# A change to a kernel

A Trainium2 kernel in raw Bass. Each change is traced through the code before it is run; then its result is given, and at the end why.

## The inputs

From the reference program:

~~~python
D_MODEL = 2048
BATCH = 1
SEQ = 256
DEPTH = 1
ATTN_WIDTH = D_MODEL // 2
ATTN_HEAD_DIM = 128
N_ATTN_HEADS = ATTN_WIDTH // ATTN_HEAD_DIM
SSM_WIDTH = D_MODEL - ATTN_WIDTH
SSM_HEAD_DIM = 64
N_SSM_HEADS = SSM_WIDTH // SSM_HEAD_DIM
N_SSM_GROUPS = 2
SSM_HEADS_PER_GROUP = N_SSM_HEADS // N_SSM_GROUPS
D_STATE = 128
SSM_CONV = 4
SSM_CHUNK = 256
SSM_CONV_CH = SSM_WIDTH + 2 * N_SSM_GROUPS * D_STATE
MOBA_BLOCK = 256
MOBA_TOPK = 3
MOBA_Q_CHUNK = 32
REL_BUCKETS = 32
REL_MAX_DIST = 128
FFN_DIM = 5632
FFN_CONV = 3
IN_COLS = 3 * ATTN_WIDTH + 2 * SSM_WIDTH + 2 * N_SSM_GROUPS * D_STATE + N_SSM_HEADS
EPS = 1e-6
GRID_W = 64
MEM_LEN = 256
NA_HEADS = 8
NA_HEAD_DIM = 128
NA_WIDTH = NA_HEADS * NA_HEAD_DIM
NA_ROWS_MAX = 8
NA_COLS = 16
MLA_HEADS = 8
MLA_Q_RANK = 512
MLA_KV_RANK = 256
MLA_NOPE_DIM = 128
MLA_ROPE_DIM = 64
MLA_V_DIM = 128
MLA_QK_DIM = MLA_NOPE_DIM + MLA_ROPE_DIM
MLA_WIDTH = MLA_HEADS * MLA_V_DIM
ROPE_THETA = 10000.0
Q_BLOCK = 128
X_HEADS = 4
def setup_inputs(seed=0):
    out = dict(first_inputs(seed))
    for name, value in second_inputs(seed + 1).items():
        if name != "x":
            out[name + "_2"] = value
    return out
def setup_inputs(seed=0):
    import zlib
    import numpy as np
    out = dict(_drawn_inputs(seed))
    spreads = {}
    factors = {'norm_mix_g': 2.761,
     'conv_ssm_b': 8.0,
     'd_skip': 4.111,
     'ssm_norm_g': 3.47,
     'norm_ffn_g': 3.278,
     'conv_ffn_b': 8.0,
     'ln_mix_2': 2.926,
     'q_norm_2': 8.0,
     'kv_norm_2': 4.916,
     'na_out_norm_2': 5.122,
     'mla_out_norm_2': 5.479,
     'ln_mem_2': 8.0,
     'mem_norm_2': 8.0,
     'ln_ffn_2': 5.037,
     'final_norm_2': 2.789}
    for name, (base, spread) in spreads.items():
        noise = np.random.default_rng([zlib.crc32(name.encode()), seed]).standard_normal(out[name].shape)
        drawn = base * np.exp(spread * noise) if base else spread * noise
        out[name] = __import__('jax').numpy.asarray(drawn.astype(out[name].dtype))
    for name, factor in factors.items():
        out[name] = (out[name] * factor).astype(out[name].dtype)
    return out
~~~

## The kernel

This version passes the check below. Parts that the changes do not touch are left out, as marked.

~~~python
from contextlib import ExitStack
import numpy as np
import concourse.bass as bass
from concourse import mybir
F32 = mybir.dt.float32
F32R = mybir.dt.float32r
I32 = mybir.dt.int32
ALU = mybir.AluOpType
ACT = mybir.ActivationFunctionType
AX_X = mybir.AxisListType.X
P = 128
D = 2048
S = 256
# ... lines 14 to 16 left out
MASKED = -3.0e38
# ... lines 18 to 21 left out
HD = 128
NH = 8
XH = 4
STATE_HEADS = 16
# ... lines 26 to 32 stand in the diff
for _name, _n in STREAM:
    T0[_name] = _t
# ... lines 35 to 41 stand in the diff
for _name, _n in GROUPS:
    G0[_name] = _g
# ... lines 44 to 46 left out
VEC = [("c", 16), ("b_ada", 96), ("mix_g", 16), ("attn_g", 8), ("ssm_g", 8), ("cs_w", 48),
# ... lines 48 to 54 left out
NVEC = _v
# ... lines 56 to 81 left out
NORM_GROUPS = dict(NORMS)
AL_XO = _a
def al_before(name):
    if name == "xo":
        return AL0["lnffn"]
    return AL0[name] + (4 if name == "lnffn" else 0)
def tmp_at(first):
# ... lines 89 to 95 stand in the diff
            return ctx.enter_context(nc.sbuf_tensor(name, shape, dt))
        def sem(name):
            return ctx.enter_context(nc.semaphore(name))
# ... lines 99 to 101 left out
        res = sb("res", [P, 16, S])
        a_hi = sb("a_hi", [P, 16, S], F32R)
        a_lo = sb("a_lo", [P, 16, S], F32R)
        arena = sb("arena", [P, 15 * 1024])
        work = sb("work", [P, 4096])
        rstd = sb("rstd", [P, 3 * S])
        vec = sb("vec", [P, NVEC])
        con = sb("con", [P, NCONST])
# ... lines 110 to 115 stand in the diff
            return arena[:, a:a + chunks * S].rearrange("p (c t) -> p c t", t=S)
        hidden = arena[:, 0:FC * S].rearrange("p (c t) -> p c t", t=S)
        ada_acc = arena[:, 11264:13312]
        ada_ring = arena[:, 13312:15360].rearrange("p (s n) -> p s n", s=2)
        q_r, k_r = region(0), region(1)
        v_r = arena[:, 4096:6144].rearrange("p (t n) -> p t n", t=2)
        xs_r, z_r, bc_r = region(3), region(4), region(5, 4)
        xtok = arena[:, 2048:4096].rearrange("p (t n) -> p t n", t=2)
        ckv_r, qn_r, kn_r = region(3), region(4), region(5)
# ... lines 125 to 130 stand in the diff
        logit = work[:, 1024:2048].rearrange("p (r n) -> p r n", r=2)
        prob = work[:, 2048:3072].rearrange("p (r n) -> p r n", r=2)
        probT = work[:, 3072:4096].rearrange("p (r n) -> p r n", r=2)
        conv = work[:, 0:2048].rearrange("p (r c t) -> p r c t", r=2, t=S)
        decay = work[:, 0:768].rearrange("p (r n) -> p r n", r=2)
        mix_m = work[:, 768:1536].rearrange("p (r n) -> p r n", r=2)
# ... lines 137 to 143 stand in the diff
        half_used = sem("half_used")
        evac = [sem("evac0"), sem("evac1")]
        evac_b = sem("evac_b")
        ones_ready = sem("ones_ready")
        ada_used, ada_summed, mod_ready = sem("ada_used"), sem("ada_summed"), sem("mod_ready")
        dve_step = sem("dve_step")
        sq_ready, sq_used, sum_done = sem("sq_ready"), sem("sq_used"), sem("sum_done")
        tmp_ready, ah_ready, al_ready = sem("tmp_ready"), sem("ah_ready"), sem("al_ready")
        res_ready = sem("res_ready")
        hid_ready, hs_ready, hl_ready = sem("hid_ready"), sem("hs_ready"), sem("hl_ready")
        silu_ready = sem("silu_ready")
        scr_stored, rel_landed = sem("scr_stored"), sem("rel_landed")
        rel_ps, rel_row = sem("rel_ps"), sem("rel_row")
# ... lines 157 to 163 stand in the diff
                                                sem("o_ready"), sem("o_evac"))
        c_ready = sem("c_ready")
        dt_exp, dt_done = sem("dt_exp"), sem("dt_done")
        xt_ready, xt_copied, gram_ready, gram_masked = (sem("xt_ready"), sem("xt_copied"),
                                                        sem("gram_ready"), sem("gram_masked"))
        seg_ready, seg_summed, decay_ready, m_ready, y_ready, y_done = (
            sem("seg_ready"), sem("seg_summed"), sem("decay_ready"), sem("m_ready"),
            sem("y_ready"), sem("y_done"))
# ... lines 172 to 178 left out
        def acc(G):
            return ps[:, 2 * (G % 2):2 * (G % 2) + 2, :].rearrange("p b (c t) -> p (b c) t", t=S)
        def acc_tok(G):
# ... lines 182 to 187 stand in the diff
            def stream_tile(t, slot, first=False):
# ... lines 189 to 215 stand in the diff
                    stream_tile(g * 4 + (93 + s), (93 + s) % 4)
            for t in range(93 + 4 * turns, TILES):
                stream_tile(t, t % 4)
            for q in range(4):
                sp.wait_ge(out_ready, q + 1)
# ... lines 221 to 236 left out
        def _(act):
            def hi(h, base):
                n = base if h is None else h + base
                tile_slot = (base // 2) % 4
                count = 16 * (base // 8 + 1)
                act.wait_ge(raw_landed[tile_slot], count if h is None else h * 2 + count)
                if h is not None or base >= SLOTS:
                    act.wait_ge(half_used, n - SLOTS + 1)
                act.copy(w_hi[:, base % 4],
                         raw[:, tile_slot, (base % 2) * HALF:(base % 2 + 1) * HALF]).then_inc(hi_ready, 1)
            def his(base, n, h=None):
                for i in range(n):
                    hi(h, base + i)
            def squares(name, source, ready):
                for q, (_, c, n, _, _) in enumerate(quads_of(NORM_GROUPS[name])):
                    ready(q)
                    k = SQ0[name] + q
                    if k >= 2:
                        act.wait_ge(sq_used, k - 1)
                    act.activation(sq[:, k % 2, 0:n * S].rearrange("p (c t) -> p c t", t=S), source(c, n),
                                   ACT.Square).then_inc(sq_ready, 1)
# ... lines 258 to 273 left out
            def evac_copy(G, dst):
                act.copy(dst, acc(G)).then_inc(evac[G % 2], 1)
# ... lines 276 to 296 stand in the diff
                    act.wait_ge(spill[G % 2], 16 * (G // 2))
# ... lines 298 to 316 stand in the diff
                group_done(H0["win"] + 8 * g)
# ... lines 318 to 329 left out
                elif g - 1 in (8, 9):
                    j = g - 1 - 8
                    act.activation(z_r[:, 4 * j:4 * j + 4, :], acc(G), ACT.Silu).then_inc(evac[G % 2], 1)
                else:
                    act.wait_ge(evac[G % 2], G // 2 + 1)
# ... lines 335 to 341 stand in the diff
                    for qt in range(2):
                        src = bass.AP(rel_dram.tensor, h * P * REL + S - 1 - P * qt, [[REL - 1, P], [1, S]])
                        act.dma_start(slot[:, qt * S:(qt + 1) * S], src).then_inc(bias_landed[u % 2], 16)
                else:
                    for qt in range(2):
                        for a in range(2):
                            off = (7 * h + 3 - 2 * qt - a) * GRID * NA_W + GRID - 1
                            src = bass.AP(rpb_dram.tensor, off,
                                          [[NA_W - 1, GRID], [GRID * NA_W, 4], [1, GRID]])
# ... lines 351 to 357 stand in the diff
                def exp(u):
                    act.wait_ge(max_ready, u + 1)
                    src = logit[:, u % 2, :] if biased else ps[:, 4 + u % 2, :]
                    for qt in range(2):
                        ins = act.activation(prob[:, u % 2, qt * S:(qt + 1) * S], src[:, qt * S:(qt + 1) * S],
                                             ACT.Exp, bias=small[:, 4 * (u % 2) + qt:4 * (u % 2) + qt + 1],
                                             scale=1.0 if biased else scale,
# ... lines 365 to 368 left out
                def copies(u):
                    act.wait_ge(pt_ready, u + 1)
                    act.copy(probT[:, u % 2, :], ps[:, 6 + u % 2, :]).then_inc(pt_copied, 1)
# ... lines 372 to 405 stand in the diff
                return q_r[:, c:c + n, :] if c < 8 else z_r[:, c - 8:c - 8 + n, :]
            def residual_ready(name):
                def wait(q):
# ... lines 409 to 412 left out
                    else:
# ... lines 414 to 420 stand in the diff
            his(H0["up"], 4)
            norm("ffn", lambda c, n: res[:, c:c + n, :], residual_ready("wout"), H0["up"])
            his(H0["up"] + 4, 4)
            def ffn_silu(par, G, i=None):
                act.wait_ge(evac[G % 2], G // 2 + 1 if i is None else i + (G // 2 + 1))
# ... lines 426 to 441 left out
            def down(name):
# ... lines 443 to 452 left out
                for n in range(2, 22):
                    act.wait_ge(half_used, base + 4 * (n - 1))
# ... lines 455 to 457 left out
            his(H0["win2"], 4)
# ... lines 459 to 487 stand in the diff
            issued = 4
            for i, (used, dst) in enumerate(dsts):
# ... lines 490 to 497 left out
                else:
                    if i == 2:
                        act.wait_ge(tmp_ready, tmp_at(al_before("qkv")) + 2)
                    act.copy(dst, acc(G)).then_inc(evac[G % 2], 1)
# ... lines 502 to 516 stand in the diff
                act.dma_start(vx_r[:, :, 512 * j:512 * j + 512], v_dram[j].rearrange("p (t n) -> p t n", t=2))\
                   .then_inc(reload_done, 16)
# ... lines 519 to 561 left out
        def _(pe):
            def wait_half(n):
                pe.wait_ge(hi_ready, n)
                pe.wait_ge(lo_ready, n)
            def half_T(slot, out4, c0, first, last, chunks=4, inc=True):
                for k in range(2):
                    for f in range(chunks):
                        w = slice(k * 512 + f * P, k * 512 + (f + 1) * P)
                        o = out4[:, f, :]
                        pe.matmul(o, w_hi[:, slot, w], a_hi[:, c0 + k, :], start=first and k == 0 and f % 2 == 0,
                                  stop=False, skip_group_check=True)
                        pe.matmul(o, w_hi[:, slot, w], a_lo[:, c0 + k, :], start=False, stop=False,
                                  skip_group_check=True)
                        mm = pe.matmul(o, w_lo[:, slot, w], a_hi[:, c0 + k, :], start=False,
                                       stop=last and k == 1, skip_group_check=True)
                mm.then_inc(half_used, 1)
            def half_N(slot, out2, c0, first, last, width=512):
                for k in range(2):
                    for t in range(2):
                        w = slice(k * 512, k * 512 + width)
                        a = slice(t * P, (t + 1) * P)
                        pe.matmul(out2[:, t, 0:width], a_hi[:, c0 + k, a], w_hi[:, slot, w],
                                  start=first and k == 0, stop=False, skip_group_check=True)
                        pe.matmul(out2[:, t, 0:width], a_lo[:, c0 + k, a], w_hi[:, slot, w],
                                  start=False, stop=False, skip_group_check=True)
                        mm = pe.matmul(out2[:, t, 0:width], a_hi[:, c0 + k, a], w_lo[:, slot, w],
                                       start=False, stop=last and k == 1, skip_group_check=True)
                mm.then_inc(half_used, 1)
            def al_quad(k):
                pe.wait_ge(al_ready, k)
            def group(kind, G, h0, al=None, i=None, chunks=4):
                n = G // 2
                pe.wait_ge(evac[G % 2], n if i is None else i + n) if (i is not None or n) else None
                for s in range(8):
                    wait_half(h0 + s + 1 if i is None else i * 16 + (h0 + s + 1))
                    if al is not None and s % 2 == 0:
                        al_quad(al + s // 2 + 1)
                    if kind == "T":
                        half_T((h0 + s) % 4, acc(G), 2 * s, s == 0, s == 7, chunks)
                    else:
                        half_N((h0 + s) % 4, acc_tok(G), 2 * s, s == 0, s == 7)
            def groups(kind, name, a, b, al=None):
                G, h = G0[name], H0[name]
                if al is not None:
                    group(kind, G + a, h + 8 * a, al)
                    a += 1
                if (b - a) // 2 >= 2:
                    n = (b - a) // 2
                    with pe.Fori(0, n) as i:
                        group(kind, G + a, h + 8 * a, i=i)
                        group(kind, G + a + 1, h + 8 * a + 8, i=i)
                    a += 2 * n
                for g in range(a, b):
                    group(kind, G + g, h + 8 * g)
            def sums(name):
                for q, (g, _, n, start, stop) in enumerate(quads_of(NORM_GROUPS[name])):
                    k = SQ0[name] + q
                    pe.wait_ge(sq_ready, k + 1)
                    for j in range(n):
                        mm = pe.matmul(ps[:, 4 + g // 2, (g % 2) * S:(g % 2) * S + S], ones[:, :],
# ... lines 622 to 624 left out
            def ada_sum(s):
# ... lines 626 to 628 left out
                for c in range(16):
                    mm = pe.matmul(ps[:, 7, c:c + 1], ada_acc[:, c * P:(c + 1) * P], ones[:, 0:1],
                                   start=True, stop=True, skip_group_check=True)
                mm.then_inc(ada_summed, 1)
            ident = const("ident")
# ... lines 634 to 645 stand in the diff
            ada_sum(2)
            groups("N", "win", 4, 6)
            groups("T", "win", 6, 8)
            ada_sum(3)
            groups("T", "win", 8, 11)
# ... lines 651 to 653 left out
            for t in range(2):
                for k in range(16):
# ... lines 656 to 662 left out
                    mm = pe.matmul(o, a_hi[:, k, a], w_lo[:, h % 4, w], start=False, stop=k == 15,
# ... lines 664 to 670 stand in the diff
                    h = u - u0
                    if u >= 2:
                        pe.wait_ge(exp_done, u - 1)
                    for qt in range(2):
                        o = ps[:, 4 + u % 2, qt * S:(qt + 1) * S]
                        a = slice(qt * P, (qt + 1) * P)
                        for c in range(chunks):
                            mm = pe.matmul(o, q_of(h, c)[:, a], k_of(h, c), start=c == 0,
                                           stop=c == chunks - 1 and rope is None, skip_group_check=True)
                        if rope is not None:
                            lo, qr, kr = rope(h)
                            mm = pe.matmul(o, qr[lo:lo + 64, a], kr[lo:lo + 64, :], start=False, stop=True,
                                           skip_group_check=True)
                    mm.then_inc(s_ready, 1)
                def turn(u):
# ... lines 686 to 691 stand in the diff
                                              prob[:, u % 2, qt * S + kt * P:qt * S + (kt + 1) * P], ident)
                    mm.then_inc(pt_ready, 1)
# ... lines 694 to 703 stand in the diff
                                           start=kt == 0, stop=kt == 1, skip_group_check=True)
                    mm.then_inc(o_ready, 1)
                scores(u0)
# ... lines 707 to 731 stand in the diff
                pe.matmul(ps[:, 4 + g, S:S + P], bc_r[:, g, P:S], bc_r[:, 2 + g, P:S], start=True,
                          stop=True, skip_group_check=True).then_inc(gram_ready, 1)
            tri, after = const("tri"), const("after")
            def segment(h):
                pe.wait_ge(seg_ready, h + 1)
# ... lines 737 to 743 stand in the diff
                pe.matmul(o[:, P:S], ones[:, :], r[:, S:S + P], start=False, stop=True,
# ... lines 745 to 747 left out
            def state_out(h):
                pe.wait_ge(m_ready, h + 1)
                c, lo = h // 2, 64 * (h % 2)
                if h == 0:
# ... lines 752 to 758 stand in the diff
                pe.matmul(o[:, P:S], xtok[:, 1, w], m[:, S:S + P], start=False, stop=True,
                          skip_group_check=True).then_inc(y_ready, 1)
            segment(0)
# ... lines 762 to 767 stand in the diff
            groups("T", "wout", 0, 4, al=al_before("mixin"))
            ada_sum(5)
            sums("ffn")
            groups("T", "up", 0, 22, al=al_before("ffn"))
            def down(name, hs0):
# ... lines 773 to 794 left out
            sums("fin")
# ... lines 796 to 803 stand in the diff
                G = G0["uq"] + g
                pe.wait_ge(evac[G % 2], G // 2)
# ... lines 806 to 822 left out
            pe.wait_ge(evac[(G + 1) % 2], (G + 1) // 2)
            for j, c in enumerate([0, 1, 2, 3, 6]):
                if j:
                    pe.wait_ge(rot_done, j)
# ... lines 827 to 833 stand in the diff
            pe.wait_ge(o_evac, 24)
            groups("T", "wout2", 0, 4, al=al_before("mixin2"))
            sums("lnmem")
            groups("T", "xq", 0, 4, al=al_before("lnmem"))
# ... lines 838 to 841 left out
            attention("x", lambda h, c: qx_r[:, 4 * h + c, :], lambda h, c: kx_r[:, 4 * h + c, :], vx_r,
                      chunks=4)
            pe.wait_ge(o_evac, 28)
            groups("T", "xo", 0, 4, al=al_before("xo"))
            sums("lnffn")
            groups("T", "gu", 0, 22, al=al_before("lnffn"))
# ... lines 848 to 851 left out
        def _(dve):
            steps = [0]
            def link(ins):
                steps[0] += 1
                ins.then_inc(dve_step, 1)
# ... lines 857 to 860 left out
            def ada_unit(u):
                s, k4 = u // 4, u % 4
                if k4 == 0 and s:
                    dve.wait_ge(ada_summed, s)
                for i in range(8):
                    n = 8 * u + i
                    dve.wait_ge(ada_landed[i % 2], 16 * (n // 2 + 1))
                    k, part = 4 * k4 + i // 2, i % 2
                    a = ada_acc[:, part * 1024:(part + 1) * 1024]
                    ck = small[:, 16 + k:17 + k]
                    if k == 0:
                        ins = dve.tensor_scalar(a, ada_ring[:, i % 2], ck, None, ALU.mult)
                    else:
                        dve.wait_ge(ada_used, n - 1)
                        ins = dve.scalar_tensor_tensor(out=a, in0=ada_ring[:, i % 2], scalar=ck, in1=a,
                                                       op0=ALU.mult, op1=ALU.add)
                    ins.then_inc(ada_used, 1)
# ... lines 878 to 980 left out
            def convolve(dst, src, w, b, taps, signal, extra=None):
# ... lines 982 to 984 left out
                for shift in range(1, taps):
                    settle(extra)
                    for c in range(4):
                        ins = dve.scalar_tensor_tensor(out=dst[:, c, shift:S], in0=src[:, c, 0:S - shift],
# ... lines 989 to 1000 left out
            def attention(kind, scale):
# ... lines 1002 to 1037 left out
                front(u0)
                for u in range(u0, u0 + n):
# ... lines 1040 to 1053 stand in the diff
            for u in range(8):
# ... lines 1055 to 1073 left out
            for t in range(2):
                ins = dve.tensor_tensor(dts[:, 0, 16 * t:16 * t + 16], acc_tok(G)[:, t, 0:16],
# ... lines 1076 to 1121 left out
            def mixing(h):
# ... lines 1123 to 1125 left out
                for t, (a, b) in enumerate([(0, S), (S, S + P)]):
                    ins = dve.scalar_tensor_tensor(out=mix_m[:, h % 2, a:b], in0=decay[:, h % 2, a:b],
                                                   scalar=dts[:, 10, 16 * t + h:16 * t + h + 1],
                                                   in1=gram[:, h // 8, a:b], op0=ALU.mult, op1=ALU.mult)
                ins.then_inc(m_ready, 1)
            def gate_y(c):
# ... lines 1132 to 1138 stand in the diff
            seg(1)
            for h in range(STATE_HEADS):
# ... lines 1141 to 1149 left out
            residual_groups("wout", gate=2, between=lambda g: ada_unit(20 + g))
# ... lines 1151 to 1182 left out
            down("down", 0, gate=5)
# ... lines 1184 to 1192 stand in the diff
            for j, c in enumerate([0, 1, 2, 3, 6]):
# ... lines 1194 to 1196 left out
                link(dve.tensor_tensor(ckv_r[:, c, :], ckv_r[:, c, :], const("cos"), ALU.mult))
# ... lines 1198 to 1204 stand in the diff
                 lambda c: col("na_g", c) if c < 8 else col("mla_g", c - 8))
# ... lines 1206 to 1234 left out
def _tiles(w, cols=512, chunks=4):
    k, n = w.shape
    w = w.reshape(k // (P * chunks), chunks, P, n // cols, cols)
    return w.transpose(3, 0, 2, 1, 4).reshape(-1, P, chunks * cols)
# ... lines 1239 to 1243 left out
    both = np.stack([gate.reshape(k, -1, 256), value.reshape(k, -1, 256)], axis=2)
# ... lines 1245 to 1250 left out
    after = (p[:, None] > p[None, :]).astype(np.float32)
# ... lines 1252 to 1270 left out
    onehot = np.zeros((32, 512), np.float32)
    onehot[bucket, np.arange(S)] = 1.0
    return consts, onehot
def _layout(a):
    w_in = a["w_in"][0]
# ... lines 1276 to 1278 left out
    rope = w_in2[:, 3840:3904]
    w_in2 = np.concatenate([w_in2[:, 0:3840], rope, rope, rope, rope], axis=1)
    uq = a["w_uq_2"][0].reshape(512, NH, 192)
    uq = np.concatenate([uq[:, :, 0:128].reshape(512, -1), uq[:, :, 128:].reshape(512, -1)], axis=1)
    ukv = a["w_ukv_2"][0].reshape(256, NH, 256)
    ukv = np.concatenate([ukv[:, :, 0:128].reshape(256, -1), ukv[:, :, 128:].reshape(256, -1)], axis=1)
# ... lines 1285 to 1291 stand in the diff
        _down_tiles(a["w_down_2"][0])])
# ... lines 1293 to 1308 left out
    vecs = np.concatenate([parts[n] for n, _ in VEC], axis=1)
    assert vecs.shape == (P, NVEC)
    turned = lambda x: x[0].T.reshape(16, P, S).transpose(1, 0, 2)
    consts, onehot = _constants()
# ... lines 1313 to 1315 left out
def kernel(**inputs):
# ... lines 1317 to 1322 left out
    out = nc.dram_tensor("out", [P, 16, S], F32, kind="ExternalOutput").ap()
# ... lines 1324 to 1329 stand in the diff
    return got.transpose(1, 0, 2).reshape(D, S).T.reshape(1, S, D)
~~~

## The check

Each version is built for the chip and then run in the instruction-level simulator with its race detector on. The run must end, and the outputs must be finite and agree with the reference within bounds. A version can fail by a data race, a semaphore race, a deadlock, NaN or inf, wrong values, a read of memory that it has not written, or a refusal by the build. The simulator fills memory that was never written with NaN and refuses most reads of bytes that still belong to an earlier tile.

## Change 1, to the kernel above

~~~diff
--- before.py
+++ after.py
@@ -26,7 +26,7 @@
 REL = 512
 NA_W = 127
 GRID = 64
-STREAM = [("xk", 16), ("xv", 16), ("win", 44), ("dt", 1), ("wout", 16), ("up", 88), ("down", 44),
+STREAM = [("xk", 16), ("win", 44), ("dt", 1), ("xv", 16), ("wout", 16), ("up", 88), ("down", 44),
           ("win2", 32), ("uq", 3), ("ukv", 2), ("wout2", 16), ("xq", 16), ("xo", 16), ("gu", 88),
           ("down2", 44)]
 T0, _t = {}, 0
@@ -35,7 +35,7 @@
     _t += _n
 TILES = _t
 H0 = {k: 2 * v for k, v in T0.items()}
-GROUPS = [("xk", 4), ("xv", 4), ("win", 11), ("dt", 1), ("wout", 4), ("up", 22), ("down", 2),
+GROUPS = [("xk", 4), ("win", 11), ("dt", 1), ("xv", 4), ("wout", 4), ("up", 22), ("down", 2),
           ("win2", 8), ("uq", 3), ("ukv", 4), ("wout2", 4), ("xq", 4), ("xo", 4), ("gu", 22),
           ("down2", 2)]
 G0, _g = {}, 0
@@ -89,7 +89,7 @@
     return first if first < al_before("lnffn") else first - 4
 HEADS = {"moba": 0, "na": 8, "mla": 16, "x": 24}
 def block_program(nc, stream, ada, xT, memT, vecs, consts, onehot, relb, rpb, out, rel_dram,
-                  rpb_dram, k_dram, v_dram):
+                  rpb_dram, k_dram, v_dram, mh_dram, ml_dram):
     ctx = ExitStack()
     with ctx:
         def sb(name, shape, dt=F32):
@@ -110,6 +110,7 @@
         ones = sb("ones", [P, P])
         mod = sb("mod", [P, 6, 16])
         small = sb("small", [P, 64])
+        stage_v = sb("stage_v", [P, 1024])
         dts = sb("dts", [P, 12, 32])
         def region(r, chunks=8, at=0):
             a = r * 2048 + at * S
@@ -125,6 +126,8 @@
         v2_r = arena[:, 12288:14336].rearrange("p (t n) -> p t n", t=2)
         qx_r, kx_r = region(0, 16), region(2, 16)
         vx_r = arena[:, 8192:12288].rearrange("p (t n) -> p t n", t=2)
+        tab_hot, tab_rel = arena[0:32, 6144:6656], arena[0:32, 6656:6664]
+        tab_row, tab_rpb = arena[0:8, 6784:6784 + REL], arena[0:56, 7296:7296 + P]
         sq = work[:, 0:2048].rearrange("p (r n) -> p r n", r=2)
         tmp = work[:, 2048:4096].rearrange("p (r n) -> p r n", r=2)
         bias = work[:, 0:1024].rearrange("p (r n) -> p r n", r=2)
@@ -137,7 +140,8 @@
         seg_in = work[:, 1536:2304].rearrange("p (r n) -> p r n", r=2)
         gram = work[:, 2304:3072].rearrange("p (g n) -> p g n", g=2)
         ps = ctx.enter_context(nc.psum_tensor("ps", [P, 8, 512], F32))
-        s_const, s_vec, s_res, s_mem = sem("s_const"), sem("s_vec"), sem("s_res"), sem("s_mem")
+        s_const, s_vec, s_res = sem("s_const"), sem("s_vec"), sem("s_res")
+        s_mem = [sem(f"s_mem{q}") for q in range(4)]
         raw_landed = [sem(f"raw_landed{i}") for i in range(RAW)]
         ada_landed = [sem(f"ada_landed{i}") for i in range(2)]
         hi_ready, lo_ready = sem("hi_ready"), sem("lo_ready")
@@ -157,7 +161,8 @@
         rpb_zero, rpb_in = sem("rpb_zero"), sem("rpb_in")
         bias_landed = [sem("bias_landed0"), sem("bias_landed1")]
         spill = [sem("spill0"), sem("spill1")]
-        reload_done = sem("reload_done")
+        spill_v, reload_done = sem("spill_v"), sem("reload_done")
+        mem_stored, mem_back = sem("mem_stored"), sem("mem_back")
         s_ready, max_ready, exp_done, p_ready = (sem("s_ready"), sem("max_ready"),
                                                  sem("exp_done"), sem("p_ready"))
         pt_ready, pt_copied, o_ready, o_evac = (sem("pt_ready"), sem("pt_copied"),
@@ -182,6 +187,12 @@
             return ps[:, 2 * (G % 2):2 * (G % 2) + 2, :]
         def acc_b(c):
             return ps[:, 4 + 2 * c:6 + 2 * c, :].rearrange("p b (c t) -> p (b c) t", t=S)
+        def head_out(u, chunks):
+            if chunks == 1:
+                return ps[:, 6 + u % 2:7 + u % 2, 0:S]
+            return acc(u)[:, 0:chunks, :]
+        def head_state(c):
+            return ps[:, 4, (c % 2) * S:(c % 2) * S + S]
         block = ctx.enter_context(nc.Block())
         @block.sync
         def _(sp):
@@ -189,27 +200,41 @@
                 if not first:
                     sp.wait_ge(lo_ready, t * 2 - 2 * RAW + 2)
                 sp.dma_start(raw[:, slot], stream[t]).then_inc(raw_landed[slot], 16)
-            def ada_unit(u, first=False):
-                for i in range(8):
+            def ada_rows(u, pair, first=False):
+                for i in (2 * pair, 2 * pair + 1):
                     if not (first and i < 2):
                         sp.wait_ge(ada_used, u * 8 + (i - 1))
                     sp.dma_start(ada_ring[:, i % 2], ada[u * 8 + i]).then_inc(ada_landed[i % 2], 16)
-            sp.dma_start(res[:, :, :], xT).then_inc(s_res, 16)
-            sp.dma_start(vec[:, :], vecs).then_inc(s_vec, 16)
-            sp.dma_start(region(0, 16), memT).then_inc(s_mem, 16)
+            for q in range(4):
+                sp.dma_start(region(0, 16)[:, 4 * q:4 * q + 4, :], memT[:, 4 * q:4 * q + 4, :])\
+                  .then_inc(s_mem[q], 16)
+                if q == 1:
+                    sp.dma_start(vec[:, :], vecs).then_inc(s_vec, 16)
             for t in range(4):
                 stream_tile(t, t, True)
-            ada_unit(0, True)
-            with sp.Fori(1, 19) as g:
+            sp.dma_start(res[:, :, :], xT).then_inc(s_res, 16)
+            for u in range(2):
+                for pair in range(4):
+                    ada_rows(u, pair, u == 0)
+            with sp.Fori(1, 4) as g:
                 for s in range(4):
                     stream_tile(g * 4 + s, s)
-                ada_unit(g)
-            stream_tile(76, 0)
-            ada_unit(19)
+                    for pair in range(2):
+                        ada_rows(g * 2 + s // 2, 2 * (s % 2) + pair)
+            with sp.Fori(4, 15) as g:
+                for s in range(4):
+                    stream_tile(g * 4 + s, s)
+                    ada_rows(g + 4, s)
+            stream_tile(60, 0)
+            for pair in range(4):
+                ada_rows(19, pair)
+            with sp.Fori(0, 4) as g:
+                for s in range(4):
+                    stream_tile(g * 4 + (61 + s), (61 + s) % 4)
             with sp.Fori(0, 4) as g:
                 for s in range(4):
                     stream_tile(g * 4 + (77 + s), (77 + s) % 4)
-                ada_unit(g + 20)
+                    ada_rows(g + 20, s)
             turns = (TILES - 93) // 4
             with sp.Fori(0, turns) as g:
                 for s in range(4):
@@ -276,21 +301,23 @@
             def group_done(halves):
                 act.wait_ge(half_used, halves)
             act.dma_start(con[:, :], consts).then_inc(s_const, 16)
-            act.dma_start(work[0:32, 2048:2560], onehot).then_inc(rel_landed, 16)
-            act.dma_start(work[0:32, 2560:2568], relb).then_inc(rel_landed, 16)
+            act.dma_start(tab_hot, onehot).then_inc(rel_landed, 16)
+            act.dma_start(tab_rel, relb).then_inc(rel_landed, 16)
             act.wait_ge(rpb_zero, 1)
-            act.dma_start(work[0:56, 3328 + 48:3328 + 79], rpb).then_inc(rpb_in, 16)
+            act.dma_start(tab_rpb[:, 48:79], rpb).then_inc(rpb_in, 16)
             act.wait_ge(s_vec, 16)
             act.activation(small[:, 16:32], col("c", 0, 16), ACT.Silu).then_inc(c_ready, 1)
             his(0, 4)
-            act.wait_ge(s_mem, 16)
-            squares("mem", lambda c, n: region(0, 16)[:, c:c + n, :], lambda q: None)
+            squares("mem", lambda c, n: region(0, 16)[:, c:c + n, :], lambda q: act.wait_ge(s_mem[q], 16))
             act.wait_ge(rel_row, 1)
-            act.dma_start(rel_dram, work[0:8, 2568:2568 + REL].unsqueeze(1).broadcast_to([8, P, REL])).then_inc(scr_stored, 16)
+            act.dma_start(rel_dram, tab_row.unsqueeze(1).broadcast_to([8, P, REL])).then_inc(scr_stored, 16)
             act.wait_ge(rpb_in, 16)
-            act.dma_start(rpb_dram, work[0:56, 3328:3328 + NA_W].unsqueeze(1).broadcast_to([56, GRID, NA_W])).then_inc(scr_stored, 16)
+            act.dma_start(rpb_dram, tab_rpb[:, 0:NA_W].unsqueeze(1).broadcast_to([56, GRID, NA_W])).then_inc(scr_stored, 16)
             split_high(0, [(c, n) for _, c, n, _, _ in quads_of(NORM_GROUPS["mem"])], 0)
             his(4, 4)
+            act.wait_ge(al_ready, 4)
+            act.dma_start(mh_dram, a_hi[:, :, :].bitcast(F32)).then_inc(mem_stored, 16)
+            act.dma_start(ml_dram, a_lo[:, :, :].bitcast(F32)).then_inc(mem_stored, 16)
             stage = [arena[:, 4096:5120], arena[:, 5120:6144]]
             def spill_group(G, dst):
                 if G >= 2:
@@ -298,19 +325,21 @@
                 act.copy(stage[G % 2], acc_tok(G).rearrange("p b n -> p (b n)")).then_inc(evac[G % 2], 1)
                 act.wait_ge(evac[G % 2], G // 2 + 1)
                 act.dma_start(dst, stage[G % 2]).then_inc(spill[G % 2], 16)
-            for G in range(1, 8):
+            for G in range(1, 4):
                 his(8 * G, 4)
                 group_done(8 * G)
-                spill_group(G - 1, k_dram[G - 1] if G - 1 < 4 else v_dram[G - 5])
+                spill_group(G - 1, k_dram[G - 1])
                 his(8 * G + 4, 4)
             his(H0["win"], 4)
             group_done(H0["win"])
-            spill_group(7, v_dram[3])
+            spill_group(3, k_dram[3])
             act.wait_ge(s_res, 16)
+            act.wait_ge(mem_stored, 32)
             norm("mix", lambda c, n: res[:, c:c + n, :], lambda q: None, H0["win"])
             his(H0["win"] + 4, 4)
-            act.wait_ge(spill[0], 64)
-            act.wait_ge(spill[1], 64)
+            act.wait_ge(scr_stored, 32)
+            act.wait_ge(spill[0], 32)
+            act.wait_ge(spill[1], 32)
             for g in range(1, 12):
                 last = g == 11
                 his(H0["win"] + 8 * g, 2 if last else 4)
@@ -335,7 +364,19 @@
                     act.activation(bc_r[:, :, :], conv[:, 0], ACT.Silu).then_inc(silu_ready, 1)
                 if not last:
                     his(H0["win"] + 8 * g + 4, 4)
-            his(H0["wout"], 2)
+            his(H0["xv"], 4)
+            def xv_group_out(j):
+                G = G0["xv"] + j
+                group_done(H0["xv"] + 8 * j + 8)
+                if j:
+                    act.wait_ge(spill_v, 16 * j)
+                act.copy(stage_v[:, :], acc_tok(G).rearrange("p b n -> p (b n)")).then_inc(evac[G % 2], 1)
+                act.wait_ge(evac[G % 2], G // 2 + 1)
+                act.dma_start(v_dram[j], stage_v[:, :]).then_inc(spill_v, 16)
+            def xv_step(n):
+                if n >= 9 and n % 8 == 1:
+                    xv_group_out(n // 8 - 1)
+                hi(None, H0["xv"] + n + 4)
             def load_bias(u, kind, h):
                 slot = bias[:, u % 2, :]
                 if kind == "moba":
@@ -351,7 +392,7 @@
                             dst = slot[a * GRID:(a + 1) * GRID, qt * S:(qt + 1) * S]
                             act.dma_start(dst.rearrange("p (r c) -> p r c", c=GRID), src)\
                                .then_inc(bias_landed[u % 2], 16)
-            def attention(kind, dst, scale, chunks=1):
+            def attention(kind, dst, scale, chunks=1, beside=None):
                 u0 = HEADS[kind]
                 n = XH if kind == "x" else NH
                 biased = kind in ("moba", "na")
@@ -372,34 +413,40 @@
                 def output(u):
                     act.wait_ge(o_ready, u + 1)
                     h = u - u0
-                    act.copy(dst[:, h * chunks:(h + 1) * chunks, :],
-                             ps[:, 2 * (u % 2):2 * (u % 2) + 2, :].rearrange("p b (c t) -> p (b c) t", t=S)
-                             [:, 0:chunks, :]).then_inc(o_evac, 1)
+                    act.copy(dst[:, h * chunks:(h + 1) * chunks, :], head_out(u, chunks)).then_inc(o_evac, 1)
                 exp(u0)
                 for u in range(u0, u0 + n):
                     if u + 1 < u0 + n:
                         exp(u + 1)
+                    if beside is not None:
+                        beside(2 * (u - u0))
                     copies(u)
+                    if beside is not None:
+                        beside(2 * (u - u0) + 1)
                     if u > u0:
                         output(u - 1)
                 output(u0 + n - 1)
-            act.wait_ge(scr_stored, 32)
             act.wait_ge(silu_ready, 3)
             load_bias(0, "moba", 0)
             load_bias(1, "moba", 1)
-            attention("moba", q_r, HD ** -0.5)
+            act.wait_ge(half_used, H0["xv"])
+            act.dma_start(a_hi[:, :, :].bitcast(F32), mh_dram).then_inc(mem_back, 16)
+            act.dma_start(a_lo[:, :, :].bitcast(F32), ml_dram).then_inc(mem_back, 16)
+            attention("moba", q_r, HD ** -0.5, beside=xv_step)
             act.wait_ge(dt_done, 1)
             act.activation(dts[:, 2, :], dts[:, 1, :], ACT.Exp)
             act.activation(dts[:, 3, 0:16], col("alog", 0, 16), ACT.Exp).then_inc(dt_exp, 1)
             for tt in range(2):
                 for hf in range(2):
                     act.wait_ge(xt_ready, 2 * tt + hf + 1)
-                    act.copy(xtok[:, tt, hf * 512:(hf + 1) * 512], ps[:, 2 * tt + hf, :]).then_inc(xt_copied, 1)
+                    act.copy(xtok[:, tt, hf * 512:(hf + 1) * 512], ps[:, 4 + 2 * tt + hf, :]).then_inc(xt_copied, 1)
             for h in range(STATE_HEADS):
                 act.wait_ge(seg_summed, h + 1)
                 if h >= 2:
                     act.wait_ge(m_ready, h - 1)
                 act.activation(decay[:, h % 2, :], ps[:, 6 + h % 2, 0:384], ACT.Exp).then_inc(decay_ready, 1)
+                xv_step(16 + h)
+            xv_group_out(3)
             def mixin_ready(q):
                 act.wait_ge(y_done, 8)
             def mixin_source(c, n):
@@ -414,7 +461,6 @@
                         G = G0[name] + q
                         act.wait_ge(evac[G % 2], G // 2 + 1)
                 return wait
-            his(H0["wout"] + 2, 2)
             norm("mixin", mixin_source, mixin_ready, H0["wout"])
             his(H0["wout"] + 4, 4)
             his(H0["wout"] + 8, 24)
@@ -459,29 +505,36 @@
             norm("fin", lambda c, n: res[:, c:c + n, :], residual_ready("down"), 0)
             norm("lnmix", lambda c, n: res[:, c:c + n, :], residual_ready("fin"), H0["win2"])
             his(H0["win2"] + 4, 4)
-            for g in range(1, 9):
-                if g < 8:
-                    his(H0["win2"] + 8 * g, 4)
-                else:
-                    his(H0["uq"], 2)
+            for g in range(1, 7):
+                his(H0["win2"] + 8 * g, 4)
                 group_done(H0["win2"] + 8 * g)
                 G = G0["win2"] + g - 1
                 if g - 1 < 4:
                     evac_copy(G, region(0, 16)[:, 4 * (g - 1):4 * g, :])
-                elif g - 1 < 6:
+                else:
                     j = g - 1 - 4
                     act.copy(v_r[:, :, 512 * j:512 * j + 512], acc_tok(G)).then_inc(evac[G % 2], 1)
-                elif g - 1 == 6:
-                    evac_copy(G, ckv_r[:, 0:4, :])
-                else:
-                    act.copy(ckv_r[:, 4:7, :], acc(G)[:, 0:3, :]).then_inc(evac[G % 2], 1)
-                if g < 8:
+                if g < 6:
                     his(H0["win2"] + 8 * g + 4, 4)
+            def win2_step(n):
+                if n == 9:
+                    group_done(H0["win2"] + 56)
+                    evac_copy(G0["win2"] + 6, ckv_r[:, 0:4, :])
+                hi(None, H0["win2"] + 48 + n + 4)
+            act.wait_ge(al_ready, al_before("lnmix") + 4)
+            load_bias(8, "na", 0)
+            load_bias(9, "na", 1)
+            attention("na", q_r, HD ** -0.5, beside=win2_step)
+            G = G0["win2"] + 7
+            group_done(H0["win2"] + 64)
+            act.copy(ckv_r[:, 4:7, :], acc(G)[:, 0:3, :]).then_inc(evac[G % 2], 1)
+            act.wait_ge(exp_done, 16)
+            act.wait_ge(pt_copied, 16)
+            act.wait_ge(o_evac, 16)
             def ckv_ready(q):
                 G = G0["win2"] + 6 + q
                 act.wait_ge(evac[G % 2], G // 2 + 1)
             norm("qkv", lambda c, n: ckv_r[:, c:c + n, :], ckv_ready, H0["uq"])
-            his(H0["uq"] + 2, 2)
             lat = H0["uq"]
             dsts = [(2, qn_r[:, 0:4, :]), (4, qn_r[:, 4:8, :]), (6, ckv_r[:, 0:4, :]),
                     (7, kn_r[:, 0:4, :]), (8, kn_r[:, 4:8, :]), (9, 0), (10, 1)]
@@ -502,15 +555,12 @@
             if issued < 14:
                 his(lat + issued, 14 - issued)
             act.wait_ge(al_ready, al_before("qkv") + 2)
-            load_bias(8, "na", 0)
-            load_bias(9, "na", 1)
-            attention("na", q_r, HD ** -0.5)
             attention("mla", qn_r, 192 ** -0.5)
             def mixin2_source(c, n):
                 return q_r[:, c:c + n, :] if c < 8 else qn_r[:, c - 8:c - 8 + n, :]
             norm("mixin2", mixin2_source, lambda q: act.wait_ge(o_evac, 16 if q < 2 else 24), H0["wout2"])
             act.wait_ge(al_ready, al_before("mixin2") + 4)
-            act.wait_ge(spill[0], 64)
+            act.wait_ge(spill_v, 64)
             for j in range(4):
                 act.dma_start(kx_r[:, 4 * j:4 * j + 4, :], k_dram[j].rearrange("p (c t) -> p c t", t=S))\
                    .then_inc(reload_done, 16)
@@ -634,12 +684,12 @@
             pe.wait_ge(ones_ready, 1)
             pe.wait_ge(s_const, 16)
             pe.wait_ge(rel_landed, 32)
-            pe.matmul(ps[0:8, 5, 0:S], work[0:32, 2560:2568], work[0:32, 2048:2048 + S],
+            pe.matmul(ps[0:8, 5, 0:S], tab_rel, tab_hot[:, 0:S],
                       start=True, stop=True).then_inc(rel_ps, 1)
             sums("mem")
-            groups("T", "xk", 0, 4, al=0)
+            groups("T", "xk", 0, 2, al=0)
             ada_sum(0)
-            groups("N", "xv", 0, 4)
+            groups("T", "xk", 2, 4)
             ada_sum(1)
             sums("mix")
             groups("T", "win", 0, 4, al=al_before("mix"))
@@ -664,7 +714,7 @@
                                    skip_group_check=True)
             mm.then_inc(half_used, 2)
             ada_sum(4)
-            def attention(kind, q_of, k_of, v, chunks=1, rope=None):
+            def attention(kind, q_of, k_of, v, chunks=1, rope=None, beside=None):
                 u0 = HEADS[kind]
                 n = XH if kind == "x" else NH
                 def scores(u):
@@ -686,6 +736,7 @@
                     pe.wait_ge(p_ready, u + 1)
                     if u >= 2:
                         pe.wait_ge(pt_copied, u - 1)
+                        pe.wait_ge(o_evac, u - 1)
                     for kt in range(2):
                         for qt in range(2):
                             mm = pe.transpose(ps[:, 6 + u % 2, kt * S + qt * P:kt * S + (qt + 1) * P],
@@ -694,10 +745,8 @@
                 def values(u):
                     h = u - u0
                     pe.wait_ge(pt_copied, u + 1)
-                    if u >= 2:
-                        pe.wait_ge(o_evac, u - 1)
                     for c in range(chunks):
-                        o = ps[:, 2 * (u % 2) + c // 2, (c % 2) * S:(c % 2) * S + S]
+                        o = head_out(u, chunks)[:, c, :]
                         for kt in range(2):
                             w = slice((h * chunks + c) * P, (h * chunks + c + 1) * P)
                             mm = pe.matmul(o, v[:, kt, w], probT[:, u % 2, kt * S:(kt + 1) * S],
@@ -707,25 +756,36 @@
                 for u in range(u0, u0 + n):
                     if u + 1 < u0 + n:
                         scores(u + 1)
+                    if beside is not None:
+                        beside(2 * (u - u0))
                     turn(u)
+                    if beside is not None:
+                        beside(2 * (u - u0) + 1)
                     if u > u0:
                         values(u - 1)
                 values(u0 + n - 1)
             for g in range(4, 6):
                 G = G0["win"] + g
                 pe.wait_ge(evac[G % 2], G // 2 + 1)
-            G = G0["dt"]
-            pe.wait_ge(evac[G % 2], G // 2 + 1)
-            attention("moba", lambda h, c: q_r[:, h, :], lambda h, c: k_r[:, h, :], v_r)
+            def xv_half(n):
+                G, s = G0["xv"] + n // 8, n % 8
+                if s == 0:
+                    pe.wait_ge(evac[G % 2], G // 2)
+                if n == 0:
+                    pe.wait_ge(mem_back, 32)
+                wait_half(H0["xv"] + n + 1)
+                half_N((H0["xv"] + n) % 4, acc_tok(G), 2 * s, s == 0, s == 7)
+            attention("moba", lambda h, c: q_r[:, h, :], lambda h, c: k_r[:, h, :], v_r, beside=xv_half)
             pe.wait_ge(silu_ready, 3)
+            pe.wait_ge(exp_done, 8)
             pe.wait_ge(o_evac, 8)
             for t in range(2):
                 for hf in range(2):
                     for c in range(4):
-                        mm = pe.transpose(ps[:, 2 * t + hf, c * P:(c + 1) * P],
+                        mm = pe.transpose(ps[:, 4 + 2 * t + hf, c * P:(c + 1) * P],
                                           xs_r[:, 4 * hf + c, t * P:(t + 1) * P], ident)
                     mm.then_inc(xt_ready, 1)
-            pe.wait_ge(exp_done, 8)
+            pe.wait_ge(xt_copied, 2)
             for g in range(2):
                 pe.matmul(ps[:, 4 + g, 0:S], bc_r[:, g, 0:P], bc_r[:, 2 + g, :], start=True, stop=True,
                           skip_group_check=True)
@@ -737,7 +797,7 @@
                 if h >= 2:
                     pe.wait_ge(decay_ready, h - 1)
                 else:
-                    pe.wait_ge(pt_copied, 7 + h)
+                    pe.wait_ge(xt_copied, 3 + h)
                 o = ps[:, 6 + h % 2, :]
                 r = seg_in[:, h % 2, :]
                 pe.matmul(o[:, 0:S], after, r[:, 0:S], start=True, stop=False, skip_group_check=True)
@@ -752,7 +812,7 @@
                     pe.wait_ge(xt_copied, 4)
                 if h % 2 == 0 and c >= 2:
                     pe.wait_ge(y_done, c - 1)
-                o = ps[lo:lo + 64, c % 2, 0:S]
+                o = head_state(c)[lo:lo + 64, :]
                 w = slice(h * 64, (h + 1) * 64)
                 m = mix_m[:, h % 2, :]
                 pe.matmul(o, xtok[:, 0, w], m[:, 0:S], start=True, stop=False, skip_group_check=True)
@@ -762,6 +822,7 @@
             for h in range(STATE_HEADS):
                 if h + 1 < STATE_HEADS:
                     segment(h + 1)
+                xv_half(16 + h)
                 state_out(h)
             sums("mixin")
             pe.wait_ge(y_done, 8)
@@ -796,8 +857,18 @@
             sums("lnmix")
             groups("T", "win2", 0, 4, al=al_before("lnmix"))
             groups("N", "win2", 4, 6)
-            group("T", G0["win2"] + 6, H0["win2"] + 48)
-            group("T", G0["win2"] + 7, H0["win2"] + 56, chunks=3)
+            def win2_half(n):
+                g, s = 6 + n // 8, n % 8
+                G = G0["win2"] + g
+                if s == 0:
+                    pe.wait_ge(evac[G % 2], G // 2)
+                wait_half(H0["win2"] + 8 * g + s + 1)
+                half_T((H0["win2"] + 8 * g + s) % 4, acc(G), 2 * s, s == 0, s == 7, 4 if g == 6 else 3)
+            for g in range(4, 6):
+                G = G0["win2"] + g
+                pe.wait_ge(evac[G % 2], G // 2 + 1)
+            attention("na", lambda h, c: q_r[:, h, :], lambda h, c: k_r[:, h, :], v_r, beside=win2_half)
+            pe.wait_ge(exp_done, 16)
             sums("qkv")
             a0, lat = al_before("qkv"), H0["uq"]
             for g in range(3):
@@ -827,7 +898,6 @@
                 pe.matmul(ps[:, 5, 0:S], const("rot"), ckv_r[:, c, :], start=True, stop=True,
                           skip_group_check=True).then_inc(rot_ready, 1)
             pe.wait_ge(rot_done, 5)
-            attention("na", lambda h, c: q_r[:, h, :], lambda h, c: k_r[:, h, :], v_r)
             attention("mla", lambda h, c: qn_r[:, h, :], lambda h, c: kn_r[:, h, :], v2_r,
                       rope=lambda h: (64 * (h % 2), ckv_r[:, h // 2, :], ckv_r[:, 6, :]))
             sums("mixin2")
@@ -1040,14 +1110,14 @@
                     if u + 1 < u0 + n:
                         front(u + 1)
                     back(u)
-            dve.memset(work[0:56, 3328:3328 + P], 0.0).then_inc(rpb_zero, 1)
-            link(dve.memset(work[0:8, 2568 + S:2568 + REL], MASKED))
+            dve.memset(tab_rpb, 0.0).then_inc(rpb_zero, 1)
+            link(dve.memset(tab_row[:, S:REL], MASKED))
             dve.wait_ge(rel_ps, 1)
             settle()
-            dve.tensor_copy(work[0:8, 2568:2568 + S], ps[0:8, 5, 0:S]).then_inc(rel_row, 1)
+            dve.tensor_copy(tab_row[:, 0:S], ps[0:8, 5, 0:S]).then_inc(rel_row, 1)
             dve.wait_ge(s_vec, 16)
-            dve.wait_ge(s_mem, 16)
-            dve.wait_ge(scr_stored, 32)
+            for q in range(4):
+                dve.wait_ge(s_mem[q], 16)
             memory = region(0, 16)
             norm("mem", lambda c: memory[:, c, :], lambda c: col("mem_g", c))
             dve.wait_ge(c_ready, 1)
@@ -1132,7 +1202,7 @@
                 dve.wait_ge(y_ready, 2 * c + 2)
                 o = work[:, 3072 + (c % 2) * S:3072 + (c % 2 + 1) * S]
                 link(dve.scalar_tensor_tensor(out=o, in0=xs_r[:, c, :], scalar=col("dskip", c),
-                                              in1=ps[:, c % 2, 0:S], op0=ALU.mult, op1=ALU.add))
+                                              in1=head_state(c), op0=ALU.mult, op1=ALU.add))
                 settle()
                 dve.tensor_tensor(z_r[:, c, :], o, z_r[:, c, :], ALU.mult).then_inc(y_done, 1)
             seg(0)
@@ -1184,9 +1254,11 @@
             norm_in_place("fin", lambda c: col("fin_g", c), res_ready)
             dve.wait_ge(res_ready, 4)
             norm("lnmix", lambda c: res[:, c, :], lambda c: col("lnmix_g", c))
+            attention("na", HD ** -0.5)
             for q in range(2):
                 G = G0["win2"] + 6 + q
                 dve.wait_ge(evac[G % 2], G // 2 + 1)
+            dve.wait_ge(o_evac, 16)
             norm("qkv", lambda c: ckv_r[:, c, :], lambda c: col("q_g", c) if c < 4 else col("kv_g", c - 4))
             G = G0["uq"] + 2
             dve.wait_ge(evac[G % 2], G // 2 + 1)
@@ -1198,7 +1270,6 @@
                 settle()
                 dve.tensor_tensor(ckv_r[:, c, :], ckv_r[:, c, :], o, ALU.add).then_inc(rot_done, 1)
                 dve.wait_ge(rot_done, j + 1)
-            attention("na", HD ** -0.5)
             attention("mla", 192 ** -0.5)
             dve.wait_ge(o_evac, 24)
             norm("mixin2", lambda c: q_r[:, c, :] if c < 8 else qn_r[:, c - 8, :],
@@ -1285,7 +1356,7 @@
     ukv = _tiles(ukv, 512, 2).reshape(2, 2, P, HALF).transpose(0, 2, 1, 3).reshape(2, P, TILE)
     up = a["w_up"][0]
     stream = np.concatenate([
-        _tiles(a["w_xk_2"][0]), _tiles(a["w_xv_2"][0]), _tiles(w_in[:, 0:5632]), dt[None],
+        _tiles(a["w_xk_2"][0]), _tiles(w_in[:, 0:5632]), dt[None], _tiles(a["w_xv_2"][0]),
         _tiles(a["w_out"][0]), _tiles(_pairs(up[:, :FF], up[:, FF:])), _down_tiles(a["w_down"][0]),
         _tiles(w_in2), _tiles(uq), ukv, _tiles(a["w_out_2"][0]), _tiles(a["w_xq_2"][0]),
         _tiles(a["w_xo_2"][0]), _tiles(_pairs(a["w_gate_2"][0], a["w_up_2"][0])),
@@ -1324,6 +1395,7 @@
     scratch = [nc.dram_tensor(n, s, F32).ap() for n, s in
                [("rel_rows", [8, P, REL]), ("rpb_rows", [56, GRID, NA_W]), ("k_spill", [4, P, 1024]),
                 ("v_spill", [4, P, 1024])]]
+    scratch += [nc.dram_tensor(n, [P, 16, S], F32).ap() for n in ("mem_high", "mem_low")]
     block_program(nc, *args, out, *scratch)
     r = _run(nc, [arrays], core_ids=[0])
     got = r.results[0]["out"]
~~~

### Trace

1. Hunks in order.
- STREAM/GROUPS: xv moves behind dt. T0: win 16, dt 60, xv 61, wout 77. H0: win 32, dt 120, xv 122, wout 154. G0: win 4, dt 15, xv 16, wout 20.
- New DRAM mh_dram, ml_dram; SBUF stage_v, 4 KiB a partition; tab_* in arena columns 6144..7424.
- s_mem becomes four semaphores; spill_v, mem_stored, mem_back are new.
- head_out: banks 6/7 for chunks 1. head_state: bank 4, two halves.
- SP: loads and ada rows reordered.
- ACT: tables, a_hi/a_lo spilled and reloaded, xv_step and win2_step run beside attention, xtok from banks 4..7, na moved ahead of qkv.
- PE: xk split, xv_half and win2_half, o_evac wait moved to turn, transposes to banks 4..7, dt evac wait removed.
- DVE: tables, scr_stored wait removed, gate_y reads head_state, na moved.
- Host: stream order and scratch.

2. Space. res, a_hi, a_lo 48 KiB, arena 60, work 16, rstd 3, raw 4×8 = 32, w_hi and w_lo 4×4 each = 32 give 191 KiB; ones, mod, small, dts add about 2.6 KiB and stage_v 4, so about 197.6 KiB before vec and con. NCONST and NVEC are left out, so the total cannot be formed.

3. head_state on PE and DVE. Before, state_out wrote `ps[lo:lo + 64, c % 2, 0:S]`, so chunk c and chunk c+1 used banks 0 and 1. Now both are `ps[:, 4, (c % 2) * S:(c % 2) * S + S]`. Are PE's write of chunk c+1 and DVE's read of chunk c kept apart?
- gate_y(c) waits `y_ready >= 2 * c + 2`, then reads head_state(c) on all 128 partitions.
- state_out(h) waits `m_ready >= h + 1`, and `if h % 2 == 0 and c >= 2: pe.wait_ge(y_done, c - 1)`.
- h=2, c=1: no y_done wait. PE writes bank 4, columns 256..511, partitions 0..63. gate_y(0) is released by y_ready 2 (h=1) and reads bank 4, columns 0..255.
- h=4, c=2: wait y_done 1, so gate_y(0) has finished; gate_y(1) reads bank 4 columns 256..511 and is not covered while PE writes columns 0..255.
- h=14, c=7: y_done 6 covers gate_y(5), not gate_y(6).
The wait `c - 1` allows one chunk in flight by design, which needed two banks. The Trainium skill, PSUM — Partial Sum Buffer, states that two engines on one bank and quadrant collide even on disjoint columns, and that the guard has to be by bank. Quadrants 0 and 1 are common here.

4. Could m_ready close it? The DVE loop body is left out. m_ready h+1 orders only DVE work issued before mixing(h). Suppose gate_y(c) comes before mixing(2c+2): state_out(2c+2) is then ordered after it. Any other placement leaves it open: gate_y(c) after mixing(2c+2) overlaps state_out(2c+2), which only waits for that mixing. A gate_y(c) placed after mixing(2c+3) still has no semaphore against state_out(2c+2) or (2c+3). On the printed lines nothing orders the pair, and the y_done count is written for the lagging case.

5. Values in bank 4. `start=True` at state_out clears bits over bank 4 on two quadrants only; each head's group finishes on PE before the next starts, and data are kept, so sums are unaffected. Is gram in banks 4/5 read out first? state_out(0) waits m_ready 1, and mixing reads `gram[:, h // 8]` in SBUF; the masking copies precede mixing on DVE only by lines left out. gram matmuls wait `xt_copied 2` (banks 4, 5), segment waits `xt_copied 3 + h` (banks 6, 7). These match the copy order 2*tt+hf.

6. head_out in banks 6/7. values(u) waits pt_copied u+1, so the copy out of bank 6+u%2 is done. turn(u+2) waits o_evac u+1, so output(u) is done. PE order is turn(u+1), values(u), turn(u+2): consistent. ACT issues output(u-1) after copies(u); PE has values(u-1) after turn(u), and turn(u+1) follows. No cycle. For x heads, turn(u) precedes values(u) and carries the o_evac wait for acc(u).

7. Removed dt wait. xv_half(0): G=16, evac[0] ≥ 8, the eighth even group is G=14. xv_half(8): G=17, evac[1] ≥ 8, the eighth odd group is G=15, dt. Banks 2/3 are so protected; the DVE increment for dt is left out. Groups 18, 19 wait 9, met by xv_group_out(0) at n=9 and (1) at n=17.

8. Interleave progress. xv_step(n) issues hi(126+n), waiting half_used ≥ 123+n, that is xv_half(n) done. ACT: beside(2i), copies(u), beside(2i+1); PE: beside(2i), turn(u), beside(2i+1). xv_half(n) needs hi 122+n, issued four steps earlier. xv_group_out(0) at n=9 needs half_used 130, xv_half(7), already done. xv_half(16) needs it, given. Last step n=31 issues half 157, wout's fourth, replacing the two removed his(…, 2). xv_group_out(3) waits 154. The lo halves come from lines left out. win2_step ends at H0+67, uq's first four halves, matching the removals.

9. a_hi reload. Stored after al_ready 4, protected by mem_stored 32 before norm mix; DVE's a_lo write follows through ah_ready in unseen lines. Reload waits half_used 122, the end of dt; PE waits mem_back 32. The bitcast keeps both sides F32, so no cast is asked of the ACT queue. mixin's a_hi write follows xv_group_out(3) on ACT.

10. Tables. Arena 6144+ is xs_r, written in the win loop after `scr_stored 32`. The PE read of tab_hot precedes rel_row, which precedes the rel_dram store. Removing DVE's scr_stored wait is harmless, since work no longer holds tables. ckv_r shares that region later and na uses regions 0..2, disjoint.

11. SP. Tiles 0..3, 4..15, 16..59, 60, 61..76, 77..92 are each issued once. ada units: 0, 1, then 2..7 (g*2+s//2, pairs 0..3), 8..18, 19, 20..23, in order. Units 0..3 need no ada_summed; unit 4 (tiles 8, 9) needs ada_sum(0), after xk group 1, tiles up to 7. With g=2, tile 8 precedes unit 4, so tiles 4..7 are out. Unit 8 beside tile 16 needs ada_sum(1) after tile 15. DVE's pacing of the units is left out.

12. spill counts: two groups each give 32. spill_v 16*j serializes stage_v; 64 before the reload. na: bias DMAs into work wait al_ready; sums("qkv") waits exp_done 16; ACT waits o_evac 16 before squares.

13. Forecast. Counts and orders of steps 6 to 12 close where printed. The one open fault is step 3: PE writes and DVE reads bank 4 in the state loop with only a one-chunk-lag wait. It depends on the unseen DVE order, but it is the first fault met. A bank conflict is expected.

Verdict before the run: it fails with a data race (chance of passing: 36 in 100).

### Result

The version failed with a data race.

~~~text
PsumBankConflict: PSUM bank conflict (core 0): PE WRITE(ps) and the earlier DVE READ(ps) both use PSUM bank 4, partitions 0-31, and nothing orders them: the earlier instruction is DVE instruction #378 and engine PE is only synchronized with DVE instructions through #375.
Prior Instruction I-16842 : DVE TensorScalarPtr wait:S[y_ready]>=2 out=[dt.float32@work_set+3072:[[4096, 128], [1, 256]]] in=[dt.float32@arena_set+6144:[[15360, 128], [1, 256]], dt.float32@vec_set+204:[[730, 128], [1, 1]], dt.float32@ps_set+2048:[[4096, 128], [1, 256]]] op0=AluOpType.mult reverse0=False op1=AluOpType.add reverse1=False apply_transpose=False is_tensor_scalar_addr=False is_scalar_tensor_tensor=True is_tensor_tensor_scan=False negate_second_output=False  update:S[dve_step]++1
Current Instruction I-6975 :  PE Matmult wait:S[m_ready]>=3 out=[dt.float32@ps_set+2304:[[4096, 64], [1, 256]]] in=[dt.float32@work_set+768:[[4096, 128], [1, 256]], dt.float32@arena_set+2176:[[15360, 128], [1, 64]]] start_tensor_calc=True stop_tensor_calc=False tile_size=(128, 64) tile_position=(0, 0) 
~~~

## Trying a fix

Step 3 found this: state_out(2), waiting `m_ready` 3, writes bank 4 from ps offset 2304, while gate_y(0), DVE #378, reads from 2048; PE knows DVE only through #375. Chunks need alternating banks, matching `c - 1`; bank 5 is otherwise used there only by gram.

~~~diff
--- before.py
+++ after.py
@@ -193,5 +193,5 @@
             return acc(u)[:, 0:chunks, :]
         def head_state(c):
-            return ps[:, 4, (c % 2) * S:(c % 2) * S + S]
+            return ps[:, 4 + c % 2, 0:S]
         block = ctx.enter_context(nc.Block())
         @block.sync
~~~

Chunk c+1 now takes the other bank, and chunk c+2 returns only after `y_done` c+1, so every reuse is ordered. Banks 0 to 3 stay with xv and banks 6 and 7 with segment. The new risk is gram's second half in bank 5: its masking read is in left-out lines, but likely precedes mixing(0), hence `m_ready` 3. The mixin sums follow `y_done` 8. A hidden fault in the moved xv or na work remains possible. Chance of passing: 83 in 100.

The patched version passed the check.

The run confirms the bank split; the patched version was not run on a chip. It cures the fault and adds no wait. It gives up the packing of both parities into bank 4, but keeps the overlap of one chunk and the rest of the change. Gram is not bank 5's only other user: just before, `ps[:, 4 + 2 * t + hf, c * P:(c + 1) * P]` writes it too. The masking order was guessed from left-out lines.

## Why change 1 failed

The deciding rule is in the Trainium skill, PSUM — Partial Sum Buffer: two engines that access one bank and quadrant at the same time collide even on disjoint columns. Before the change, neighbouring chunks used banks 0 and 1, so a `y_done` wait that lags by one chunk was enough. On a chip an overlap would raise PSUM_COLLISION and could give the reader wrong data (not run).

The trace in hindsight. Step 3 decided it, and it holds. Step 4 had to leave the order of the left-out DVE loop open; the message settles it for the first pair, placing gate_y(0) after the last DVE instruction with which PE had synchronized, likely of mixing(2). Steps 2, 5, 7, 8, 9 and 11 leaned on left-out lines; the patched version passes the check with those lines unchanged.

To carry over. When two PSUM buffers that two different engines use in alternation are packed into one bank, check whether the existing wait lets one engine access one buffer while the other engine accesses the other; a wait that lags by one buffer needs separate banks or quadrants.
